# A change to a kernel

A Trainium2 kernel in Tile. Each change is traced through the code before it is run; then its result is given, and at the end why.

## The inputs

From the reference program:

~~~python
D_MODEL = 1024
BATCH = 1
SEQ = 256
DEPTH = 1
D_RNN = 1024
RNN_BLOCKS = 16
RNN_BW = D_RNN // RNN_BLOCKS
CONV_W = 4
LRU_C = 8.0
N_HEADS = 16
N_KV = 4
HEAD_DIM = 64
GROUP = N_HEADS // N_KV
WINDOW = 128
BLOCK_Q = 128
Q_DIM = N_HEADS * HEAD_DIM
KV_DIM = N_KV * HEAD_DIM
N_EXPERTS = 32
TOP_K = 4
D_FF = 1024
SWIGLU_LIMIT = 7.0
SWIGLU_ALPHA = 1.702
MOE_BLOCK = 128
EPS = 1e-6
SPLITS = (D_RNN, D_RNN, Q_DIM, KV_DIM, KV_DIM, D_MODEL, D_MODEL)
D_IN = sum(SPLITS)
kernel_name = "hybrid_rglru_swa_sink_moe_block"
_drawn_inputs = setup_inputs
def setup_inputs(seed: int = 0) -> dict:
    key = jax.random.key(seed)
    ks = jax.random.split(key, 24)
    f32 = jnp.float32
    L = DEPTH
    def nrm(k, shape, scale):
        return jax.random.normal(k, shape, f32) * scale
    def gain(k, shape):
        return 1.0 + 0.05 * jax.random.normal(k, shape, f32)
    u = jax.random.uniform(ks[12], (L, D_RNN), f32, 0.9, 0.999)
    sig = u ** (1.0 / LRU_C)
    rg_lambda = jnp.log(sig) - jnp.log1p(-sig)
    return {
        "x": nrm(ks[0], (BATCH, SEQ, D_MODEL), 1.0),
        "c": nrm(ks[1], (BATCH, D_MODEL), 1.0),
        "w_ada": nrm(ks[2], (L, D_MODEL, 6 * D_MODEL), 0.5 * D_MODEL ** -0.5),
        "b_ada": nrm(ks[3], (L, 6 * D_MODEL), 0.02),
        "norm_pre_mix": gain(ks[4], (L, D_MODEL)),
        "norm_post_mix": gain(ks[5], (L, D_MODEL)),
        "norm_pre_ffn": gain(ks[6], (L, D_MODEL)),
        "norm_post_ffn": gain(ks[7], (L, D_MODEL)),
        "w_in": nrm(ks[8], (L, D_MODEL, D_IN), D_MODEL ** -0.5),
        "b_in": nrm(ks[9], (L, D_IN), 0.02),
        "conv_w": nrm(ks[10], (L, CONV_W, D_RNN), CONV_W ** -0.5),
        "conv_b": nrm(ks[11], (L, D_RNN), 0.02),
        "rg_w_a": nrm(ks[13], (L, RNN_BLOCKS, RNN_BW, RNN_BW), RNN_BW ** -0.5),
        "rg_b_a": nrm(ks[14], (L, D_RNN), 0.02),
        "rg_w_x": nrm(ks[15], (L, RNN_BLOCKS, RNN_BW, RNN_BW), RNN_BW ** -0.5),
        "rg_b_x": nrm(ks[16], (L, D_RNN), 0.02),
        "rg_lambda": rg_lambda,
        "attn_sinks": nrm(ks[17], (L, N_HEADS), 0.5),
        "w_o_rnn": nrm(ks[18], (L, D_RNN, D_MODEL), D_RNN ** -0.5),
        "w_o_attn": nrm(ks[19], (L, Q_DIM, D_MODEL), Q_DIM ** -0.5),
        "w_out": nrm(ks[20], (L, D_MODEL, D_MODEL), D_MODEL ** -0.5),
        "router_w": nrm(ks[21], (L, D_MODEL, N_EXPERTS), D_MODEL ** -0.5),
        "router_b": nrm(ks[22], (L, N_EXPERTS), 0.01),
        "moe_w1": nrm(jax.random.fold_in(ks[23], 0), (L, N_EXPERTS, D_MODEL, 2 * D_FF), D_MODEL ** -0.5),
        "moe_b1": nrm(jax.random.fold_in(ks[23], 1), (L, N_EXPERTS, 2 * D_FF), 0.02),
        "moe_w2": nrm(jax.random.fold_in(ks[23], 2), (L, N_EXPERTS, D_FF, D_MODEL), D_FF ** -0.5),
        "moe_b2": nrm(jax.random.fold_in(ks[23], 3), (L, N_EXPERTS, D_MODEL), 0.02),
    }
def setup_inputs(seed=0):
    import zlib
    import numpy as np
    out = dict(_drawn_inputs(seed))
    spreads = {}
    factors = {'norm_post_ffn': 4.123,
     'rg_b_a': 8.0,
     'rg_b_x': 8.0,
     'attn_sinks': 4.331,
     'router_b': 3.359,
     'moe_b1': 8.0,
     'moe_b2': 8.0}
    for name, (base, spread) in spreads.items():
        noise = np.random.default_rng([zlib.crc32(name.encode()), seed]).standard_normal(out[name].shape)
        drawn = base * np.exp(spread * noise) if base else spread * noise
        out[name] = __import__('jax').numpy.asarray(drawn.astype(out[name].dtype))
    for name, factor in factors.items():
        out[name] = (out[name] * factor).astype(out[name].dtype)
    return out
~~~

## The kernel

This version passes the check below. Parts that the changes do not touch are left out, as marked.

~~~python
import math
from contextlib import ExitStack
import concourse.bass as bass
import concourse.tile as tile
from concourse import mybir
from concourse._compat import with_exitstack
F32 = mybir.dt.float32
F32R = mybir.dt.float32r
I32 = mybir.dt.int32
AF = mybir.ActivationFunctionType
OP = mybir.AluOpType
AX = mybir.AxisListType
ENG = mybir.EngineType
P = 128
D = 1024
S = 256
KC = D // P
NH = 16
E = 32
CAP = 64
ROUNDS = ((0, CAP), (64, 32), (96, 64), (160, 64), (224, 32))
# ... lines 22 to 28 stand in the diff
NEG = -1.0e30
PLAN = {0: ('', 'g0 s1'), 1: ('', 'h0 c1 s0 c0'), 2: ('A', 'g1 m1 A'), 3: ('R1 A M00 m0', 'h1 A R0 X00'), 4: ('d1 M01', 's3 X01'), 5: ('d0 M02', 'X02 E00 D0 A M10 A'), 6: ('', 'M11 N00 X10 M12'), 7: ('E01 s2 X11 N01', 'X12 T000 A'), 8: ('P00 T010', 'E10 c2 A T011'), 9: ('P01 m2', 'N10 c3 E11'), 10: ('', 'N11 D1 g3 q0 q1 S0 T100'), 11: ('P10 A T110', 'R2 T111 g2 m3'), 12: ('R3 P11', 'h2 A'), 13: ('S1', 'h3 d2 D2 d3 D3 A'), 14: ('', 'q2 S2 q3 y0 S3'), 15: ('A y2', ''), 16: ('y1', 'A'), 17: ('', 'A y3'), 19: ('', 'A A')}
ISSUE = {-1: 'wwaww', 0: 'aw', 2: 'w', 5: 'a', 8: 'aw', 11: 'w', 14: 'aa', 19: 'aw', 21: 'w', 22: 'aw', 28: 'w', 29: 'w', 31: 'w', 33: 'a', 36: 'aa', 37: 'aw', 42: 'w', 43: 'wawwa', 49: 'w', 50: 'w', 52: 'awa', 54: 'w', 60: 'w', 64: 'e', 69: 'ww', 71: 'e', 72: 'e', 74: 'e', 76: 'eee'}
BIG = 3.0e38
VEC = {}
_o = 0
for _n, _w in (("b_ada", 48), ("n_pre_mix", 8), ("n_post_mix", 8), ("n_pre_ffn", 8), ("n_post_ffn", 8),
               ("b_xr", 8), ("b_gr", 8), ("b_q", 8), ("b_k", 2), ("b_ga_r", 8), ("b_ga_a", 8),
               ("cw0", 8), ("cw1", 8), ("cw2", 8), ("cw3", 8), ("cb", 8), ("rba", 8), ("rbx", 8), ("lam", 8)):
    VEC[_n] = (_o, _w)
# ... lines 39 to 43 left out
def tile_hybrid_block(ctx: ExitStack, tc: tile.TileContext, x_in, c, vecs, rows, w_ada, w_g1, w_qk, w_v, w_gate,
                      w_bd, w_or, w_oa, w_o, w_router, w1, b1, w2, b2, out):
    nc = tc.nc
    consts = ctx.enter_context(tc.tile_pool(name="consts", bufs=1))
    big = ctx.enter_context(tc.tile_pool(name="big", bufs=1))
    ring = ctx.enter_context(tc.tile_pool(name="ring", bufs=RING))
    sm = ctx.enter_context(tc.tile_pool(name="sm", bufs=2))
    psum = ctx.enter_context(tc.tile_pool(name="psum", bufs=1, space=bass.MemoryType.PSUM))
    before_experts = ExitStack()
    tmp = before_experts.enter_context(tc.tile_pool(name="tmp", bufs=5))
    ctx.enter_context(tc.manual_schedule())
    def wtile(src, shape, queue=nc.sync):
        t = ring.tile([P] + list(shape), F32, name="w", tag="w")
        queue.dma_start(out=t, in_=src)
        return t
    def rtile(shape, name):
        return ring.tile([P] + list(shape), F32, name=name, tag="w")
    def t2(shape=(512,), parts=P, name="t2"):
        return tmp.tile([parts] + list(shape), F32, name=name, tag="t2")
    def bank(tag, shape=(512,), parts=P):
        return psum.tile([parts] + list(shape), F32, name="bank_" + tag, tag=tag, bufs={"p": 3, "a": 5}[tag])
    x = big.tile([P, 2, D], F32, name="x", tag="x")
    cs = rtile((2, D), "cs")
    cb, sc_ = cs[:, 0], cs[:, 1]
    nc.sync.dma_start(out=cb, in_=bass.AP(tensor=c.tensor, offset=c.offset, ap=[[0, P], [1, D]]))
    for t in range(2):
        nc.sync.dma_start(out=x[:, t], in_=x_in[:, t])
    wada = [ring.tile([P, 2, D], F32, name="w", tag="w")]
    for n in range(2):
        nc.sync.dma_start(out=wada[0][:, n], in_=w_ada[0, :, n])
    vec = tmp.tile([P, NVEC], F32, name="vec", bufs=1)
    nc.scalar.dma_start(out=vec, in_=vecs)
    def v(name, j=None):
        o, w = VEC[name]
        return vec[:, o:o + w] if j is None else vec[:, o + j:o + j + 1]
    small = consts.tile([P, 8], F32, name="small")
    eps, warm, ssq, nv, den_g = [small[:, i:j] for i, j in ((0, 1), (1, 2), (2, 4), (4, 6), (6, 8))]
    nc.vector.memset(eps, EPS)
    zero = t2((512,), name="zero")
    nc.vector.memset(zero, 0.0)
    b = bank("p")
    for _ in range(WARM):
        nc.tensor.matmul(b, zero[:, :P], zero, start=True, stop=True)
    diff = t2((P,), name="diff")
    nc.gpsimd.iota(diff, pattern=[[1, P]], base=0, channel_multiplier=-1, allow_small_or_imprecise_dtypes=True)
    ident = consts.tile([P, P], F32, name="ident")
    nc.vector.tensor_scalar(ident, diff, 0.0, None, op0=OP.is_equal)
    iota = consts.tile([P, S], F32, name="iota")
    nc.gpsimd.iota(iota, pattern=[[1, S]], base=0, channel_multiplier=0, allow_small_or_imprecise_dtypes=True)
    nd = t2((P + S,), name="nd")
    nd0, nd1 = nd[:, :P], nd[:, P:]
    nc.gpsimd.iota(nd0, pattern=[[1, P]], base=0, channel_multiplier=-1, allow_small_or_imprecise_dtypes=True)
    nc.gpsimd.affine_select(out=nd0, in_=nd0, pattern=[[-1, P]], compare_op=OP.is_ge, fill=NEG, base=0,
                            channel_multiplier=1)
    nc.gpsimd.iota(nd1, pattern=[[1, S]], base=-P, channel_multiplier=-1, allow_small_or_imprecise_dtypes=True)
    nc.gpsimd.affine_select(out=nd1, in_=nd1, pattern=[[-1, S]], compare_op=OP.is_ge, fill=NEG, base=P,
                            channel_multiplier=1)
    nc.gpsimd.affine_select(out=nd1, in_=nd1, pattern=[[1, S]], compare_op=OP.is_ge, fill=NEG, base=-1,
                            channel_multiplier=-1)
# ... lines 103 to 105 left out
    lt = consts.tile([P, 4, 8], F32, name="lt")
    ada = consts.tile([P, 48], F32, name="ada")
    junk = rtile((2, D), "junk")
    nc.scalar.activation(junk[:, 0], x[:, 0], AF.Square, accum_out=ssq[:, 0:1])
    nc.vector.scalar_tensor_tensor(junk[:, 1], x[:, 1], 1.0, x[:, 1], op0=OP.mult, op1=OP.mult,
                                   accum_out=ssq[:, 1:2])
    def ada_dot(wt, n, j):
        nc.vector.scalar_tensor_tensor(wt[:, n], wt[:, n], 1.0, sc_, op0=OP.mult, op1=OP.mult,
                                       accum_out=ada[:, j:j + 1])
    rt = sm.tile([P, 2], F32, name="rs")
    nc.scalar.activation(rt, ssq, AF.Sqrt, bias=eps, scale=1.0 / D)
    nc.vector.reciprocal(rt, rt)
    xn = rtile((2, D), "xn")
    nc.scalar.activation(xn[:, 0], x[:, 0], AF.Copy, scale=rt[:, 0:1])
    nc.vector.tensor_scalar(xn[:, 1], x[:, 1], rt[:, 1:2], None, op0=OP.mult)
    ada_dot(wada[0], 0, 0)
    xnT = rtile((KC, S), "xnT")
    for i in range(4):
        b = bank("a", (2, S))
        for n in range(2):
            for t in range(2):
                nc.tensor.transpose(b[:, n, t * P:(t + 1) * P], xn[:, t, (2 * i + n) * P:(2 * i + n + 1) * P], ident)
        nc.scalar.activation(xnT[:, 2 * i:2 * i + 2], b, AF.Copy)
# ... lines 129 to 131 left out
    scb = consts.tile([P, KC], F32, name="scb")
    ada_dot(wada[0], 1, 8)
    o_, _ = VEC["b_ada"]
    nc.vector.tensor_scalar(scb, vec[:, o_ + 8:o_ + 16], 1.0, None, op0=OP.add)
    hT = {}
    am = consts.tile([P, 2, KC], F32, name="am")
    xr = big.tile([P, KC, S + 3], F32, name="xr", tag="A")
    nc.vector.memset(xr[:, :, 0:3], 0.0)
    def split(w, pool=True, mid=lambda: None):
        hi, lo = [ring.tile([P, 2 * D], F32R, name=n_, tag="w") for n_ in ("hi", "lo")]
        parts = []
        for h in range(2):
            c_ = slice(h * D, (h + 1) * D)
            nc.scalar.activation(hi[:, c_], w[:, c_], AF.Copy)
            if h == 0:
                mid()
            (nc.gpsimd if h and pool else nc.vector).tensor_tensor(lo[:, c_], w[:, c_], hi[:, c_], op=OP.subtract)
            parts.append((hi[:, c_], lo[:, c_]))
        return parts
    THREE = ((0, 0), (0, 1), (1, 0))
    def mm3(o, w, z, start, stop, **kw):
        for i, (m, n) in enumerate(THREE):
            nc.tensor.matmul(o, w[m], z[n], start=start and i == 0, stop=stop and i == 2, **kw)
    hTh = big.tile([P, KC, S], F32R, name="hTh", tag="h")
    hTl = ring.tile([P, KC, S], F32R, name="hTl", tag="w")
    def split_h(k):
        nc.scalar.activation(hTh[:, k], hT[k], AF.Copy)
        nc.vector.tensor_tensor(hTl[:, k], hT[k], hTh[:, k], op=OP.subtract)
    def lru_scales():
        z, q, p = lt[:, 0], lt[:, 1], lt[:, 2]
        nc.vector.tensor_scalar(q, z, 2.0, None, op0=OP.add)
# ... lines 163 to 166 left out
        for n in (15, 13, 11, 9, 7, 5, 3):
            nc.vector.scalar_tensor_tensor(p, p, 1.0 / n, q, op0=OP.add, op1=OP.mult)
        nc.vector.scalar_tensor_tensor(p, p, 1.0, z, op0=OP.add, op1=OP.mult)
# ... lines 170 to 177 left out
    for k in range(KC):
# ... lines 179 to 194 left out
        if k < PLAIN:
            for f in range(16):
                nc.tensor.matmul(g1(f), wt[:, f * P:(f + 1) * P], hT[k], start=k == 0 and f % 2 == 0, stop=False,
                                 skip_group_check=True)
# ... lines 199 to 214 left out
    def mm_pair(w, z, mid, late=False):
        b = bank("p", (2, S))
        turns = [(n, i, k) for n in range(2) for i in range(3) for k in range(KC)]
        if late:
            turns.sort(key=lambda t: t[2])
        for j, (n, i, k) in enumerate(turns):
# ... lines 221 to 223 left out
            nc.tensor.matmul(b[:, n], w[n][m][:, k * P:(k + 1) * P], z[l][:, k],
                             start=k == 0 and i == 0 and (n == 0 or not late), stop=k == KC - 1 and i == 2,
                             skip_group_check=True)
# ... lines 227 to 284 left out
    def rnn_gates(u, bb):
        _, r_, i_, a_ = unit(u)
# ... lines 287 to 323 left out
    def y_parts(u):
        c_ = slice(2 * u, 2 * u + 2)
        y = gr[:, c_]
        if not yr:
            yr.extend(ring.tile([P, KC, S], F32R, name="yr", tag="w") for _ in range(2))
# ... lines 329 to 334 left out
    def att_mm(pr, st):
        blk, gs = STEPS[st]
        n = P * (blk + 1)
        bb = [bank("a", (len(gs), n)) for _ in range(2)]
# ... lines 339 to 368 left out
    def att_exp(pr, half):
        if half == 0:
            nc.scalar.activation(ess[pr], ess[pr], AF.Exp)
        for blk, gs in STEPS:
            t = att_tile(pr, half, blk, gs[0])
            for i, g in enumerate(gs):
                h = half * 4 + g
                nc.scalar.activation(t[:, i], t[:, i], AF.Exp, bias=nms[pr][:, blk, h:h + 1],
                                     accum_out=dens[pr][:, blk, h:h + 1])
    def att_norm(pr, half):
        den = dens[pr][:, :, half * 4:half * 4 + 4]
        nc.vector.tensor_tensor(den, den, ess[pr][:, :, half * 4:half * 4 + 4], op=OP.add)
        nc.vector.reciprocal(den, den)
        for blk, gs in STEPS:
            t = att_tile(pr, half, blk, gs[0])
            nc.gpsimd.tensor_tensor(t, t, den[:, blk, gs[0]:gs[0] + len(gs), None].to_broadcast(list(t.shape)),
                                    op=OP.mult)
    pTs = {}
    def att_turn(pr, blk, kbs):
        for kb in kbs:
            for half in range(2):
                b = bank("a", (4, P))
                for g in range(4):
                    t = att_tile(pr, half, blk, 0 if blk == 0 else g // 2 * 2)
                    gi = g if blk == 0 else g % 2
                    nc.tensor.transpose(b[:, g], t[:, gi, kb * P:(kb + 1) * P], ident)
                pT = pTs[kb, half] = t2((4, P))
                if half == 0:
                    nc.scalar.activation(pT, b, AF.Copy)
                else:
                    nc.vector.tensor_copy(pT, b)
    def att_apply(pr, blk):
        o = bank("a", (4, P))
# ... lines 402 to 406 left out
        if not ya:
            ya.append(big.tile([P, KC, S], F32R, name="ya", tag="q"))
            ya.append(ring.tile([P, KC, S], F32R, name="ya", tag="w"))
        hi, lo = [t[:, pr * 4:pr * 4 + 4, blk * P:(blk + 1) * P] for t in ya]
        nc.scalar.activation(hi, o, AF.Copy)
        nc.vector.tensor_tensor(lo, o, hi, op=OP.subtract)
# ... lines 413 to 415 left out
    order = [(E // 2 + i) % E for i in range(E)]
    w_in_, whl, w1_first = {}, {}, []
    rest = [*range(8, 12), *range(16, 20), *range(12, 16), *range(20, 24)]
    order_a = list(rest)
    assert "".join(ISSUE.values()).count("w") == NW and "".join(ISSUE.values()).count("a") == len(rest)
    def issue(point):
        for kind in ISSUE.get(point, ""):
            if kind == "e":
                w1_first.append(wtile(w1[order[0], len(w1_first)], (2 * D,)))
            elif kind == "a":
                m = order_a[len(late)]
                late[m] = wtile(w_ada[m], (2, D))
# ... lines 428 to 446 left out
    row = tmp.tile([P, NROW], F32, name="row", bufs=1)
    nc.sync.dma_start(out=cb, in_=w_bd)
    nc.sync.dma_start(out=row, in_=bass.AP(tensor=rows.tensor, offset=rows.offset, ap=[[0, P], [1, NROW]]))
    rw = tmp.tile([P, KC, E], F32, name="rw", bufs=1)
# ... lines 451 to 457 left out
    def run(tasks):
        for task in tasks.split():
            kind, n = task[0], [int(z) for z in task[1:]]
            if kind == "A":
                ada_run(rest.pop(0))
# ... lines 463 to 472 left out
            else:
                {"s": conv_start, "c": conv, "g": gelu, "h": gelu2, "d": decay, "D": decay2, "q": mult_sqrt, "S": scan,
                 "y": y_parts, "E": att_exp, "N": att_norm, "P": att_apply}[kind](*n)
    mgp = []
    def merge_a(i, b):
        c_ = slice(2 * i, 2 * i + 2)
        nc.vector.scalar_tensor_tensor(mg[:, c_], mgate[0][:, c_], 1.0, b, op0=OP.add, op1=OP.mult)
    def merge_r(i, b):
        if not mgp:
            mgp.extend(big.tile([P, KC, S], F32R, name="mgp", tag=tag) for tag in ("sgr", "gr"))
        c_ = slice(2 * i, 2 * i + 2)
        t = t2((2, S))
        nc.vector.scalar_tensor_tensor(t, mgate[1][:, c_], 1.0, b, op0=OP.add, op1=OP.mult)
        nc.vector.tensor_tensor(mg[:, c_], mg[:, c_], t, op=OP.add)
        nc.scalar.activation(mgp[0][:, c_], mg[:, c_], AF.Copy)
        nc.vector.tensor_tensor(mgp[1][:, c_], mg[:, c_], mgp[0][:, c_], op=OP.subtract)
# ... lines 489 to 491 left out
    for i in range(22):
        if i == 14:
            mg = big.tile([P, KC, S], F32, name="mg", tag="h")
        mid, after = PLAN.get(i, ("", ""))
        step(i, evac[i], lambda: run(mid))
        if i == 0:
            for f in range(8):
                b_ = g1b[4 + f // 2][:, (f % 2) * S:(f % 2 + 1) * S]
                nc.vector.tensor_scalar(gr[:, f], b_, v("b_gr", f), None, op0=OP.add)
        run(after)
    nc.vector.tensor_tensor(ada[:, 16:48], ada[:, 16:48], vec[:, o_ + 16:o_ + 48], op=OP.add)
    gm, a2, gf, sh2 = ada[:, 16:24], ada[:, 32:40], ada[:, 40:48], ada[:, 24:32]
    nc.vector.tensor_tensor(gm, gm, v("n_post_mix"), op=OP.mult)
    nc.vector.scalar_tensor_tensor(a2, a2, 1.0, v("n_pre_ffn"), op0=OP.add, op1=OP.mult)
    nc.vector.tensor_tensor(gf, gf, v("n_post_ffn"), op=OP.mult)
    def spread(dst, col):
        for i in range(2):
            b = bank("p")
            for n in range(4):
                k = 4 * i + n
                nc.tensor.transpose(b[:, n * P:(n + 1) * P], col[:, k:k + 1].to_broadcast([P, P]), ident)
            nc.scalar.activation(dst(i), b, AF.Copy)
    rws = big.tile([P, 2, D], F32, name="rws", tag="h")
# ... lines 515 to 528 stand in the diff
    top = consts.tile([P, 2, 8], F32, name="top")
    mk = consts.tile([P, 2, E + 4], F32, name="mk")
    gate = consts.tile([P, 2, E], F32, name="gate")
    gslot = consts.tile([P, 4], F32, name="gslot")
    mask = consts.tile([P, 2, E], F32, name="mask")
    pos = consts.tile([P, 2, E], F32, name="pos")
    sums = consts.tile([P, 2, 4], F32, name="sums")
    cnt = consts.tile([1, E], I32, name="cnt")
    mixb = {(t, h): bank("a") for t in range(2) for h in range(2)}
    def halves(h):
        return slice(h * 512, (h + 1) * 512)
    def w_out(t, ks):
        for h in range(2):
            for k in ks:
# ... lines 543 to 545 left out
    def square(src, t, i):
        j = t2()
        nc.scalar.activation(j, src, AF.Square, accum_out=sums[:, t, i:i + 1])
    def first_half(t, i, e=EPS):
        part = sm.tile([P, 1], F32, name="part")
        nc.vector.tensor_scalar(part, sums[:, t, i:i + 1], 1.0 / D, e, op0=OP.mult, op1=OP.add)
        return part
    def rstd2(t, i, part=None):
        part = first_half(t, i) if part is None else part
        r = sm.tile([P, 1], F32, name="rs2")
        nc.scalar.activation(r, sums[:, t, i + 1:i + 2], AF.Sqrt, bias=part, scale=1.0 / D)
        nc.vector.reciprocal(r, r)
        return r
    def residual(t, mid=lambda: None):
        m = [t2() for _ in range(2)]
# ... lines 561 to 567 left out
        for h in range(2):
            s = halves(h)
            nc.vector.scalar_tensor_tensor(x[:, t, s], m[h], r, x[:, t, s], op0=OP.mult, op1=OP.add)
            square(x[:, t, s], t, 2 + h)
        for h in range(2):
            s = halves(h)
            nc.vector.tensor_tensor(ht[:, t, s], x[:, t, s], rws[:, 1, s], op=OP.mult)
# ... lines 575 to 577 left out
    def norm2(t, part, mid=lambda: None):
        mid()
        r = rstd2(t, 2, part)
        nc.vector.tensor_scalar(ht[:, t, halves(0)], ht[:, t, halves(0)], r, None, op0=OP.mult)
        nc.scalar.activation(ht[:, t, halves(1)], ht[:, t, halves(1)], AF.Copy, scale=r)
    def turn_h2(t):
        for h in range(2):
            b = bank("p", (4, P))
            for n in range(4):
                nc.tensor.transpose(b[:, n], ht[:, t, (4 * h + n) * P:(4 * h + n + 1) * P], ident)
            if h == 0:
                nc.vector.tensor_copy(h2T[:, t, 0:4], b)
            else:
                nc.scalar.activation(h2T[:, t, 4:8], b, AF.Copy)
    def shifts():
        b = bank("p", (E,))
        for k in range(KC):
            nc.tensor.matmul(b, sh2[:, k:k + 1].to_broadcast([P, P]), rw[:, k], start=k == 0, stop=k == KC - 1)
        nc.vector.tensor_tensor(row[:, 272:304], row[:, 272:304], b, op=OP.add)
    def logits(t):
        lb = bank("p", (E,))
# ... lines 599 to 601 left out
    def choose(t, lb):
        nc.vector.tensor_tensor(lg[:, t, :E], lb, row[:, 272:304], op=OP.add)
        nc.vector.max(out=top[:, t], in_=lg[:, t, :E])
        nc.vector.memset(top[:, t, 4:8], -BIG)
        nc.vector.match_replace(out=mk[:, t], in_to_replace=top[:, t], in_values=lg[:, t], imm_value=BIG)
        nc.vector.tensor_scalar(mask[:, t], mk[:, t, :E], 1.0e38, None, op0=OP.is_ge)
    def number(t):
        pb = bank("p", (E,))
# ... lines 610 to 612 left out
        nc.vector.scalar_tensor_tensor(pos[:, t], pb, 1.0, mask[:, t], op0=OP.add, op1=OP.mult)
        nc.vector.tensor_scalar(pos[:, t], pos[:, t], -1.0, None, op0=OP.add)
    def weigh():
        nc.vector.tensor_scalar(nv, top[:, :, 0], -1.0, None, op0=OP.mult)
        for t in range(2):
            nc.scalar.activation(gate[:, t], lg[:, t, :E], AF.Exp, bias=nv[:, t:t + 1])
        for t in range(2):
            nc.vector.scalar_tensor_tensor(gate[:, t], gate[:, t], 1.0, mask[:, t], op0=OP.mult, op1=OP.mult,
                                           accum_out=den_g[:, t:t + 1])
        nc.vector.reciprocal(den_g, den_g)
# ... lines 623 to 634 stand in the diff
        xg, pms = xgs[b]
        if ps is None:
# ... lines 637 to 646 stand in the diff
                nc.scalar.activation(xg[:, f].rearrange("p e s -> p (e s)"), ps[:, n], AF.Identity, bias=sh2[:, f:f + 1])
        return ps
    for i in range(22, 26):
        step(i, None)
        if i < 24:
            for t in range(2):
                w_out(t, range(2 * i - 44, 2 * i - 42))
        if i == 22:
            shifts()
            spread(lambda i: rws[:, 0, halves(i)], gm)
# ... lines 657 to 659 left out
    def keep_warm(n):
        for _ in range(n):
            nc.tensor.matmul(warm_b, ident, rws[:, 0, halves(0)], start=True, stop=True)
    b0 = order[0] // 4
    pm0 = t2((2, 4, CAP))
# ... lines 665 to 669 left out
    warm_b = bank("a")
# ... lines 671 to 680 left out
    pss = [gather(b0, i, (0,), bank("a", (2, 4 * CAP))) for i in range(2)]
    choose(1, lb)
    number(1)
    pss += [gather(b0, i, (0,), bank("a", (2, 4 * CAP))) for i in range(2, 4)]
    slots(b0, 1, pm0[:, 1])
    xgs[b0] = (big.tile([P, KC, 4, CAP], F32, name="xg", tag="A" if b0 % 2 else "gr"), pm0)
    gather(b0, 0, (1,), pss[0])
    nb = bank("p", (E,), 1)
    for t in range(2):
        nc.tensor.matmul(nb, ones[:, 0:1], mask[:, t], start=t == 0, stop=t == 1)
    nc.vector.tensor_copy(cnt, nb)
    at_end = sorted(order[:AGAIN] + order[-2:])
    assert at_end == list(range(at_end[0], at_end[0] + AGAIN + 2))
    most = consts.tile([1, 1], I32, name="most")
# ... lines 695 to 714 stand in the diff
        xg = t3("aT", (j_, q_, w))
        nc.vector.tensor_tensor(xg, turned(xs).rearrange("p j (q s) -> p j q s", q=q_),
# ... lines 717 to 732 stand in the diff
                    nc.tensor.matmul(o[q * w:(q + 1) * w, :n_], xk(k), w1t[k][:, c0:c0 + n_], start=k == 0,
                                     stop=k == KC - 1)
        return bb
    def swiglu(bb, r=0):
        n_ = shape(r)[3]
        g, l = [b[:, :n_] for b in bb]
        gl, s, li = t3("gl", (n_,)), t3("ys", (n_,)), t3("aT" if r else "li", (n_,))
        nc.vector.tensor_scalar(gl, g, LIMIT, None, op0=OP.min)
        nc.scalar.activation(s, gl, AF.Sigmoid, scale=ALPHA)
        nc.vector.tensor_scalar(li, l, LIMIT, -LIMIT, op0=OP.min, op1=OP.max)
        nc.vector.scalar_tensor_tensor(li, li, 1.0, gl, op0=OP.add, op1=OP.mult)
        nc.vector.tensor_tensor(li, li, s, op=OP.mult)
        return li
    def turned(li):
        n = li.shape[-1] // P
        ps = bank("p", (n, P))
        for j in range(n):
            nc.tensor.transpose(ps[:, j], li[:, j * P:(j + 1) * P], ident)
        return ps
    def turn(li, aT):
# ... lines 753 to 764 stand in the diff
        for t in range(2):
# ... lines 766 to 777 stand in the diff
        for k in ks:
            lhs = aT[:, k % j_, k // j_ * w:(k // j_ + 1) * w]
# ... lines 780 to 807 stand in the diff
                b = bank("p")
                nc.tensor.matmul(b, gT[:E, t * P:(t + 1) * P], b2s[h], start=True, stop=True)
                nc.scalar.activation(ff[:, t, halves(h)], b, AF.Copy)
    engines = [ENG.PE, ENG.Activation, ENG.DVE]
    def more(n, r, body):
        with tc.If(n > ROUNDS[r][0]):
            body(r)
            if r + 1 < len(ROUNDS):
                more(n, r + 1, body)
    def w1_load(e, spaces=()):
        ts = w1_first if e == order[0] else []
        for k in range(len(ts), KC):
            if k < KC - len(spaces):
                ts.append(wtile(w1[e, k], (2 * D,)))
            else:
                t = big.tile([P, 2 * D], F32, name="w", tag=spaces[k - KC])
                nc.sync.dma_start(out=t, in_=w1[e, k])
                ts.append(t)
        return ts
    def w2_load(e):
        ts = [wtile(w2[e, k], (2, D)) for k in range(3 if e == order[-1] else 4)]
        if e == order[-1]:
            ts.append(rtile((2, D), "w"))
            for i in range(2):
                nc.sync.dma_start(out=ts[3][:, i], in_=w2[e, 3, :, i])
        return ts
    def first_more(e, r, w1t):
        if r == 1 and not shared:
            spare[:] = [bank("a"), bank("a")]
        x1 = gather1(e, r)
        first(e, lambda k: x1[:, k % x1.shape[1], k // x1.shape[1]], w1t, bb=spare, r=r)
        turn(swiglu(spare, r), held[e % 2, r])
    def second_more(e, r, w2t):
        G = spots(e, marks(e, r), 1)
        combine(G, second(held[e % 2, r], w2t, G, y=shared[0] if shared else None, r=r), r)
    held, act, num, w1ts, w2ts, spare, shared = {}, {}, {}, {}, {}, [], []
    e = order[0]
    w1ts[e] = w1_load(e)
    bb = None
    xk = lambda e: lambda k: xgs[e // 4][0][:, k, e % 4]
    gather(b0, 1, (1,), pss[1])
    bb = first(e, xk(e), w1ts[e], range(0, 2))
    gather(b0, 2, (1,), pss[2])
    bb = first(e, xk(e), w1ts[e], range(2, 4), bb)
    gather(b0, 3, (1,), pss[3])
    bb = first(e, xk(e), w1ts[e], range(4, 8), bb)
    weigh()
    act[e] = swiglu(bb)
# ... lines 856 to 883 stand in the diff
            bias2(gT)
            halls = [big.tile([P, 4, P], F32, name="held", tag=tag) for tag in "kv"]
            hall = big.tile([P, 4, 4, P], F32, name="held", tag="sgr")
            halls += [hall[:, i] for i in range(4)]
# ... lines 888 to 905 stand in the diff
    with tc.If(some > CAP):
        spare[:] = [bank("a"), bank("a")]
        shared.append(bank("a"))
        note(e)
        more(num[e], 1, lambda r: first_more(e, r, w1ts[e]))
        flat = w1ts[e]
        wt = [w.rearrange("p (a b) -> p a b", a=2) for w in flat[:4]]
        for f in order[:AGAIN]:
            again = nc.values_load(cnt[:, f:f + 1], engines=every, min_val=0, max_val=S,
                                   skip_runtime_bounds_check_because="a count of the tokens")
            with tc.If(again > CAP):
                for k in range(KC):
                    nc.scalar.dma_start(out=flat[k], in_=w1[f, k])
                first_more(f, 1, flat)
                more(again, 2, lambda r: first_more(f, r, flat))
                for k in range(4):
                    nc.scalar.dma_start(out=wt[k], in_=w2[f, k])
                second_more(f, 1, wt)
                more(again, 2, lambda r: second_more(f, r, wt))
        more(num[p_], 1, lambda r: second_more(p_, r, w2ts[p_]))
        more(num[e], 1, lambda r: second_more(e, r, w2ts[e]))
    act[e] = swiglu(bb)
    nc.scalar.activation(warm, eps, AF.Sqrt)
    y = second(aT_p, w2ts[p_], Gs[0], range(0, 2), bank("p"))
    aT_e = t3("aT", (4, P))
    turn(act[e], aT_e)
    y = second(aT_p, w2ts[p_], Gs[0], range(2, 4), y)
    fb = {(t, h): bank("a") for t in range(2) for h in range(2)}
    for (t, h), b in fb.items():
        nc.tensor.matmul(b, ident, ff[:, t, halves(h)], start=True, stop=False, skip_group_check=True)
    def combine_last(G, ys, stop):
        for i, t, h in ((0, 0, 0), (0, 0, 1), (0, 1, 0), (1, 0, 0), (1, 0, 1), (0, 1, 1), (1, 1, 0), (1, 1, 1)):
            qs = slice(h * CAP, (h + 1) * CAP)
            nc.tensor.matmul(fb[t, h], G[0][qs, t * P:(t + 1) * P], ys[i][qs], start=False, stop=stop and i == 1,
                             skip_group_check=True)
    ys = second(aT_p, w2ts[p_], Gs[0], range(4, 8), y)
    y = second(aT_e, w2ts[e], Gs[1], range(0, 2), bank("p"))
    combine_last(Gs[0], ys, False)
    combine_last(Gs[1], second(aT_e, w2ts[e], Gs[1], range(2, 8), y), True)
    os, junk = [rtile((2, 2, 512), n_) for n_ in ("os", "junk")]
    def out_square(t, h):
        nc.scalar.activation(junk[:, t, h], fb[t, h], AF.Square, accum_out=sums[:, t, h:h + 1])
    def out_gain(t, h):
        nc.vector.tensor_tensor(os[:, t, h], fb[t, h], gfr[:, h], op=OP.mult)
    def out_add(t, h, r, vector=True):
        o = os[:, t, h]
        if vector:
            nc.vector.scalar_tensor_tensor(o, o, r, x[:, t, halves(h)], op0=OP.mult, op1=OP.add)
        else:
            nc.scalar.activation(o, o, AF.Copy, scale=r)
            nc.gpsimd.tensor_tensor(o, o, x[:, t, halves(h)], op=OP.add)
# ... lines 957 to 973 left out
def kernel(**inputs):
    import numpy as np
    import concourse.bacc as bacc
# ... lines 977 to 986 left out
    cut = np.cumsum([0, D, D, D, 256, 256, D, D])
# ... lines 988 to 990 left out
    def pairs(w):
        n = w.shape[1] // 256
        return w.reshape(KC, P, n, 2, P).transpose(2, 1, 3, 0, 4)
    ada_order = [j for k in range(8) for j in (k, 8 + k)] + list(range(16, 48))
    w_ada = a["w_ada"].T.reshape(48, P, D)[ada_order].reshape(24, 2, P, D).transpose(0, 2, 1, 3)
# ... lines 996 to 1000 left out
    bd = np.stack([a[n].reshape(KC, 2, 64, 64).transpose(1, 2, 0, 3).reshape(P, KC, 64)
                   for n in ("rg_w_a", "rg_w_x")], axis=1).reshape(P, D)
    apart = lambda z: np.concatenate([z[..., 0::2], z[..., 1::2]], axis=-1)
    arrays = {
        "x": a["x"].reshape(2, P, D).transpose(1, 0, 2),
# ... lines 1006 to 1011 left out
        "w_v": wi[4].reshape(KC, P, S).transpose(1, 0, 2),
        "w_gate": np.concatenate([pairs(wi[6]), pairs(wi[5])], axis=0),
        "w_bd": bd,
        "w_or": pairs(a["w_o_rnn"]),
        "w_oa": pairs(a["w_o_attn"][perm]),
        "w_o": a["w_out"].reshape(4, 2, P, D).transpose(0, 2, 1, 3).reshape(4, P, 2 * D),
        "w_router": a["router_w"].reshape(KC, P, E).transpose(1, 0, 2),
        "w1": apart(a["moe_w1"]).reshape(E, KC, P, 2 * D),
        "b1": apart(a["moe_b1"]).reshape(4 * E, 512),
        "w2": a["moe_w2"].reshape(E, 4, 2, P, D).transpose(0, 1, 3, 2, 4),
# ... lines 1022 to 1028 stand in the diff
        tile_hybrid_block(tc, *args)
    r = run_bass_kernel_spmd(nc, [arrays], core_ids=[0])
    return r.results[0]["out_0_dram"][None]
~~~

## The check

Each version is built for the chip and then run in the instruction-level simulator with its race detector on. The run must end, and the outputs must be finite and agree with the reference within bounds. A version can fail by a data race, a semaphore race, a deadlock, NaN or inf, wrong values, a read of memory that it has not written, or a refusal by the build. The simulator fills memory that was never written with NaN and refuses most reads of bytes that still belong to an earlier tile. Tile gives a tile its slot at its first write; tiles of one tag take their slots in the order in which the code first writes them, while other ready work may be reordered; a deadlock over slots is found when the kernel is built.

## Change 1, to the kernel above

~~~diff
--- before.py
+++ after.py
@@ -22,7 +22,7 @@
 EPS = 1e-6
 LIMIT = 7.0
 ALPHA = 1.702
-RING = 17
+RING = 18
 WARM = 5
 KW = (2, 2, 1)
 AGAIN = 6
@@ -515,14 +515,27 @@
     b2s = [big.tile([E, 512], F32, name="b2s", tag=tag) for tag in ("k", "v")]
     for i in range(2):
         nc.scalar.dma_start(out=b2s[i], in_=b2[:, i * 512:(i + 1) * 512])
-    b1s = consts.tile([P, 512], F32, name="b1s")
-    nc.scalar.dma_start(out=b1s, in_=b1)
+    b1t, b1r = [t2() for _ in range(2)], consts.tile([P, 2, 512], F32R, name="b1r")
+    for h in range(2):
+        for i in range(2):
+            nc.scalar.dma_start(out=b1t[h][64 * i:64 * i + 64], in_=b1[64 * h:64 * h + 64])
+    sel = consts.tile([P, 64], F32R, name="sel")
+    nc.vector.tensor_tensor(sel, ident[:, 0:64], ident[:, 64:128], op=OP.add)
+    sel2 = consts.tile([64, E], F32R, name="sel2")
+    nc.vector.tensor_tensor(sel2, ident[:64, 0:E], ident[:64, E:2 * E], op=OP.add)
+    slot = consts.tile([P, 2], F32, name="slot")
+    nc.gpsimd.iota(slot[:, 0:1], pattern=[[0, 1]], base=0, channel_multiplier=1, allow_small_or_imprecise_dtypes=True)
+    nc.vector.tensor_scalar(slot[:, 1:2], slot[:, 0:1], float(CAP), -float(CAP), op0=OP.is_ge, op1=OP.mult)
+    nc.vector.tensor_tensor(slot[:, 0:1], slot[:, 0:1], slot[:, 1:2], op=OP.add)
+    for h in range(2):
+        nc.scalar.activation(b1r[:, h], b1t[h], AF.Copy)
+        nc.vector.tensor_tensor(b1r[64:, h], b1t[h][64:], b1r[64:, h], op=OP.subtract)
     counts_ = t2((2, P), name="before")
     before, ones = counts_[:, 0], counts_[:, 1]
     nc.gpsimd.iota(before, pattern=[[1, P]], base=0, channel_multiplier=-1, allow_small_or_imprecise_dtypes=True)
     nc.vector.tensor_scalar(before, before, 0.0, None, op0=OP.is_gt)
     nc.vector.memset(ones, 1.0)
-    ht = big.tile([P, 2, D], F32, name="ht", tag="q")
+    ht = rtile((2, D), "ht")
     h2T = big.tile([P, 2, KC, P], F32, name="h2T", tag="A")
     lg = consts.tile([P, 2, E + 4], F32, name="lg")
     nc.gpsimd.memset(lg[:, :, E:], -BIG)
@@ -623,12 +636,20 @@
         for t in range(2):
             nc.vector.tensor_scalar(gate[:, t], gate[:, t], den_g[:, t:t + 1], None, op0=OP.mult)
     xgs = {}
+    hts = []
+    def split_tokens():
+        hth = big.tile([P, 2, D], F32R, name="hth", tag="q")
+        htl = ring.tile([P, 2, D], F32R, name="htl", tag="w")
+        for t in range(2):
+            nc.scalar.activation(hth[:, t], ht[:, t], AF.Copy)
+            nc.gpsimd.tensor_tensor(htl[:, t], ht[:, t], hth[:, t], op=OP.subtract)
+        hts.extend((hth, htl))
     def slots(b, t, out):
         nc.vector.tensor_tensor(out, iota[:, None, 0:CAP].to_broadcast([P, 4, CAP]),
                                 pos[:, t, 4 * b:4 * b + 4, None].to_broadcast([P, 4, CAP]), op=OP.is_equal)
     def gather(b, i, ts=range(2), ps=None):
         if b not in xgs:
-            pms = t3("pm", (2, 4, CAP))
+            pms = t3("pm", (2, 4, CAP), F32R)
             for t in range(2):
                 slots(b, t, pms[:, t])
             xgs[b] = (big.tile([P, KC, 4, CAP], F32, name="xg", tag="A" if b % 2 else "gr"), pms)
@@ -637,10 +658,12 @@
             ps = bank("p", (2, 4 * CAP))
         for n in range(2):
             f = 2 * i + n
+            parts = hts or [ht]
             for t in ts:
-                nc.tensor.matmul(ps[:, n], ht[:, t, f * P:(f + 1) * P], pms[:, t].rearrange("p a b -> p (a b)"),
-                                 start=t == 0 and n == 0 if len(ts) == 1 else t == 0, stop=t == 1,
-                                 skip_group_check=len(ts) == 1)
+                for j, z in enumerate(parts):
+                    nc.tensor.matmul(ps[:, n], z[:, t, f * P:(f + 1) * P], pms[:, t].rearrange("p a b -> p (a b)"),
+                                     start=t == 0 and n == 0 if len(ts) == 1 else t == 0 and j == 0,
+                                     stop=t == 1 and j == len(parts) - 1, skip_group_check=len(ts) == 1)
         if ts[-1] == 1:
             for n in range(2):
                 f = 2 * i + n
@@ -695,20 +718,22 @@
     nc.vector.tensor_reduce(most, cnt[:, at_end[0]:at_end[-1] + 1], axis=AX.X, op=OP.max)
     before_experts.close()
     tmp2 = ctx.enter_context(tc.tile_pool(name="tmp2", bufs=1))
-    def t3(tag, shape=(512,)):
-        return tmp2.tile([P] + list(shape), F32, name=tag, tag=tag, bufs=1)
+    def t3(tag, shape=(512,), dtype=F32):
+        return tmp2.tile([P] + list(shape), dtype, name=tag, tag=tag, bufs=1)
     def shape(r):
         s0, w = ROUNDS[r]
         return s0, w, P // w, D // (P // w)
     def gather1(e, r):
         s0, w, q_, n_ = shape(r)
-        pms = t3("gl", (2, w))
+        pms = t3("gl", (2, w), F32R)
         for t in range(2):
             nc.vector.tensor_scalar(pms[:, t], iota[:, s0:s0 + w], pos[:, t, e:e + 1], None, op0=OP.is_equal)
         ps = bank("p", (n_,))
         for t in range(2):
             for q in range(q_):
-                nc.tensor.matmul(ps[q * w:(q + 1) * w], pms[:, t], ht[:, t, q * n_:(q + 1) * n_], start=t == 0, stop=t == 1)
+                for j, z in enumerate(hts):
+                    nc.tensor.matmul(ps[q * w:(q + 1) * w], pms[:, t], z[:, t, q * n_:(q + 1) * n_],
+                                     start=t == 0 and j == 0, stop=t == 1 and j == 1)
         xs = t3("ys", (n_,))
         nc.scalar.activation(xs, ps, AF.Copy)
         j_ = n_ // P
@@ -717,16 +742,27 @@
                                 sh2.rearrange("p (q j) -> p j q", q=q_)[:, :, :, None].to_broadcast([P, j_, q_, w]),
                                 op=OP.add)
         return xg
+    picks = {}
+    def pick(e):
+        picks[e] = tmp2.tile([P, 2, 2, CAP], F32R, name="pick", tag="pick", bufs=2)
+        nc.gpsimd.tensor_copy(picks[e].rearrange("p a b s -> p (a b) s"),
+                              sel[:, 4 * e % 64:4 * e % 64 + 4, None].to_broadcast([P, 4, CAP]))
     def first(e, xk, w1t, ks=range(KC), bb=None, r=0):
         _, w, q_, n_ = shape(r)
         bb = bb or (bank("a"), bank("a"))
+        if e not in picks:
+            pick(e)
         for k in ks:
             if k == KC - 1:
                 for i, o in enumerate(bb):
+                    c0, rows_ = (4 * e + 2 * i) % 64, b1r[:, e // 16]
+                    if w == CAP:
+                        nc.tensor.matmul(o, picks[e][:, i].rearrange("p a b -> p (a b)"), rows_, start=False, stop=False)
+                        continue
                     for q in range(q_):
-                        c0 = 4 * e + 2 * i + q * n_ // 512
-                        nc.tensor.matmul(o[q * w:(q + 1) * w, :n_], ident[:, c0:c0 + 1].to_broadcast([P, w]),
-                                         b1s[:, q * n_ % 512:q * n_ % 512 + n_], start=False, stop=False)
+                        nc.tensor.matmul(o[q * w:(q + 1) * w, :n_],
+                                         sel[:, c0 + q // 2:c0 + q // 2 + 1].bitcast(F32).to_broadcast([P, w]),
+                                         rows_[:, q % 2 * n_:q % 2 * n_ + n_].bitcast(F32), start=False, stop=False)
             for i, o in enumerate(bb):
                 for q in range(q_):
                     c0 = i * D + q * n_
@@ -753,12 +789,12 @@
         nc.scalar.activation(aT, turned(li), AF.Copy)
     def marks(e, r):
         s0, w, q_, _ = shape(r)
-        pg = t3("gl" if r else "pg", (2, q_, w))
+        pg = t3("gl", (2, q_, w))
         for t in range(2):
             nc.vector.tensor_scalar(pg[:, t], iota[:, None, s0:s0 + w].to_broadcast([P, q_, w]), pos[:, t, e:e + 1], None,
                                     op0=OP.is_equal)
         return pg
-    def spots(e, pg, i=0, G=None):
+    def spots(e, pg, i=1, G=None):
         ps = bank("p", (S + 1,))
         for t in range(2):
             nc.tensor.transpose(ps[:, t * P:(t + 1) * P], pg[:, t].rearrange("p a b -> p (a b)"), ident)
@@ -766,12 +802,12 @@
             nc.tensor.matmul(ps[:, S:], pg[:, t].rearrange("p a b -> p (a b)"), gate[:, t, e:e + 1], start=t == 0,
                              stop=t == 1)
         if G is None:
-            G = tmp2.tile([P, S], F32R, name="G", tag=("G", "G1")[i], bufs=1)
+            G = tmp2.tile([P, S], F32R, name="G", tag="G1", bufs=1)
         g = gslot[:, i:i + 1]
         nc.scalar.activation(G, ps[:, :S], AF.Copy)
         nc.scalar.activation(g, ps[:, S:], AF.Copy)
         return G, g
-    def second(aT, w2t, G, ks=range(KC), y=None, r=0):
+    def second(aT, w2t, G, ks=range(KC), y=None, r=0, raw=False):
         _, w, q_, n_ = shape(r)
         y = y or bank("a")
         j_ = n_ // P
@@ -780,28 +816,49 @@
             for q in range(q_):
                 nc.tensor.matmul(y[q * w:(q + 1) * w, :n_], lhs, w2t[k // 2][:, k % 2, q * n_:(q + 1) * n_],
                                  start=k == 0, stop=k == KC - 1)
-        if ks[-1] < KC - 1:
-            return y
+        return y if ks[-1] < KC - 1 or raw else second_out(y, G, r)
+    def second_out(y, G, r=0):
+        n_ = shape(r)[3]
         hi, lo = [tmp2.tile([P, n_], F32R, name="ys", tag=tag, bufs=1) for tag in ("ys", "gl")]
         nc.scalar.activation(hi, y[:, :n_], AF.Copy, scale=G[1])
         nc.vector.scalar_tensor_tensor(lo, y[:, :n_], G[1], hi, op0=OP.mult, op1=OP.subtract)
         return hi, lo
-    def combine(G, ys, r=0):
+    def combine(G, ys, r=0, ts=range(2)):
         _, w, q_, n_ = shape(r)
-        for t in range(2):
-            for q in range(q_):
-                b, qs = bank("p", (n_,)), slice(q * w, (q + 1) * w)
+        for t in ts:
+            for q0 in range(0, q_, 2):
+                b = {q: bank("p", (n_,)) for q in (q0, q0 + 1)}
                 for i in (1, 0):
-                    nc.tensor.matmul(b, G[0][qs, t * P:(t + 1) * P], ys[i][qs], start=i == 1, stop=i == 0)
-                d = ff[:, t, q * n_:(q + 1) * n_]
-                nc.vector.tensor_tensor(d, d, b, op=OP.add)
-    def gates_turned():
-        ps = bank("p", (S,), E)
-        for t in range(2):
-            nc.tensor.transpose(ps[:, t * P:(t + 1) * P], gate[:, t], ident)
+                    for q in b:
+                        qs = slice(q * w, (q + 1) * w)
+                        nc.tensor.matmul(b[q], G[0][qs, t * P:(t + 1) * P], ys[i][qs], start=i == 1, stop=i == 0)
+                for q in b:
+                    d = ff[:, t, q * n_:(q + 1) * n_]
+                    nc.vector.tensor_tensor(d, d, b[q], op=OP.add)
+    bt = consts.tile([64, 2, S], F32R, name="bt")
+    def rows_turned():
+        ps = bank("p", (2, S), 64)
+        for i, z in enumerate((pos, gate)):
+            for t in range(2):
+                z2 = t3("gl", (2, E))
+                nc.vector.tensor_copy(z2, z[:, t, None, :].to_broadcast([P, 2, E]))
+                nc.tensor.transpose(ps[:, i, t * P:(t + 1) * P], z2.rearrange("p a b -> p (a b)"), ident)
         gT = t3("pm", (S,))
-        nc.vector.tensor_copy(gT[:E], ps)
+        nc.vector.tensor_copy(gT[:E], ps[:E, 1])
+        nc.scalar.activation(bt, ps, AF.Copy)
+        nc.vector.tensor_tensor(bt[E:, 1], ps[E:, 1], bt[E:, 1], op=OP.subtract)
+        nc.vector.tensor_scalar(bt[E:, 0], ps[E:, 0], 0.0, None, op0=OP.mult)
         return gT
+    def spots0(e, i=0, G=None):
+        ps = bank("p", (2, S))
+        nc.tensor.matmul(ps, sel2[:, e:e + 1].to_broadcast([64, P]), bt, start=True, stop=True)
+        if G is None:
+            G = tmp2.tile([P, S], F32R, name="G", tag="G", bufs=1)
+        g = gslot[:, i:i + 1]
+        nc.vector.tensor_scalar(G, ps[:, 0], slot[:, 0:1], None, op0=OP.is_equal)
+        nc.vector.scalar_tensor_tensor(t3("pg", (S,)), G, 1.0, ps[:, 1], op0=OP.mult, op1=OP.mult,
+                                       accum_out=g)
+        return G, g
     def bias2(gT):
         for t in range(2):
             for h in range(2):
@@ -856,28 +913,35 @@
     def note(e):
         num[e] = nc.values_load(cnt[:, e:e + 1], engines=engines, min_val=0, max_val=S,
                                 skip_runtime_bounds_check_because="a count of the tokens")
+    rest = lambda: None
     for n in range(1, E - 1):
         p_, e = order[n - 1], order[n]
         if n == 1:
-            gT = gates_turned()
+            gT = rows_turned()
+            split_tokens()
         w1ts[e] = w1_load(e, ("sgr", "h", "A") if n == 1 else ())
         if n == E - 2:
-            bb = first(e, xk(e), w1ts[e], range(0, 4))
+            bb = first(e, xk(e), w1ts[e], range(0, 1))
+            rest()
+            bb = first(e, xk(e), w1ts[e], range(1, 4), bb)
             tail = rtile((2048,), "tail")
             gfr = tail[:, :D].rearrange("p (a b) -> p a b", a=2)
             spread(lambda i: gfr[:, i], gf)
             Gt = tmp2.tile([P, 2, S], F32R, name="G", tag="pm", bufs=1)
-            Gs = [spots(f, marks(f, 0), 2 + i, Gt[:, i]) for i, f in enumerate(order[-2:])]
+            Gs = [spots0(f, 2 + i, Gt[:, i]) for i, f in enumerate(order[-2:])]
             aT_p = tail[:, D:D + 512].rearrange("p (a b) -> p a b", a=4)
-        bb = first(e, xk(e), w1ts[e], range(4, 8), bb) if n == E - 2 else first(e, xk(e), w1ts[e])
+            bb = first(e, xk(e), w1ts[e], range(4, 8), bb)
+        else:
+            bb = first(e, xk(e), w1ts[e], range(0, 1))
+            rest()
+            bb = first(e, xk(e), w1ts[e], range(1, 8), bb)
         if n >= AGAIN:
             note(e)
             more(num[e], 1, lambda r: first_more(e, r, w1ts[e]))
         w2ts[p_] = w2_load(p_)
-        pg = marks(p_, 0)
         aT = t3("aT", (4, P))
         turn(act[p_], aT)
-        G = spots(p_, pg)
+        G = spots0(p_)
         act[e] = swiglu(bb)
         if n == 1:
             ff = big.tile([P, 2, D], F32, name="ff", tag="h")
@@ -888,18 +952,22 @@
             for i in range(2):
                 held.update({(i, 2): halls[i], (i, 3): halls[2 + i], (i, 1): halls[4 + i][:, 0:2],
                              (i, 4): halls[4 + i][:, 2:4]})
+        y = second(aT, w2ts[p_], G, raw=True)
         if n > AGAIN:
             more(num[p_], 1, lambda r: second_more(p_, r, w2ts[p_]))
-        ys = second(aT, w2ts[p_], G)
+        ys = second_out(y, G)
         if n < E - 4:
             for i in (0, 1) if n == 1 else (n % 4,):
                 gather(order[n - n % 4 + 4] // 4, i)
         if n == E - 2:
             turn(act[e], aT_p)
-        combine(G, ys)
+        combine(G, ys, ts=(0,))
+        rest = lambda G=G, ys=ys: combine(G, ys, ts=(1,))
     p_, e = order[-2:]
     w1ts[e], w2ts[p_], w2ts[e] = w1_load(e), w2_load(p_), w2_load(e)
-    bb = first(e, xk(e), w1ts[e])
+    bb = first(e, xk(e), w1ts[e], range(0, 1))
+    rest()
+    bb = first(e, xk(e), w1ts[e], range(1, 8), bb)
     every = engines + [ENG.SP]
     some = nc.values_load(most, engines=every, min_val=0, max_val=S,
                           skip_runtime_bounds_check_because="a count of the tokens")
@@ -1022,7 +1090,7 @@
         "b2": a["moe_b2"],
     }
     arrays = {f"in_{k}_dram": np.ascontiguousarray(z) for k, z in arrays.items()}
-    nc = bacc.Bacc("TRN2", target_bir_lowering=False, num_devices=1)
+    nc = bacc.Bacc("TRN2", target_bir_lowering=False, num_devices=1, dynamic_dma_scratch_size=2048)
     args = [nc.dram_tensor(k, z.shape, F32, kind="ExternalInput").ap() for k, z in arrays.items()]
     args.append(nc.dram_tensor("out_0_dram", (S, D), F32, kind="ExternalOutput").ap())
     with tile.TileContext(nc) as tc:
~~~

### Trace

1. Inventory, in diff order.
- RING 17 to 18.
- `b1s` becomes two `t2` tiles `b1t` plus `b1r` [P,2,512] F32R; new consts `sel`, `sel2`, `slot`.
- `ht` moves from big tag "q" to the ring tag "w".
- `split_tokens` makes `hth` (tag "q") and `htl` (ring). `gather` and `gather1` loop over the parts with F32R `pms`.
- `picks`/`pick` with tag "pick", bufs=2, and the bias matmul in `first` rewritten.
- `marks` always uses "gl"; `spots` always uses "G1" and gslot column 1.
- `second` is split into `second` and `second_out`; `combine` takes `ts` and pairs "p" banks.
- `gates_turned` becomes `rows_turned` with `bt`; `spots0` is new.
- The expert loop defers `combine(ts=(1,))` through `rest`.
- The DMA scratch size becomes 2048.

2. Bias rows. `b1` is (128, 512). For h=1, rows 64..127 land on partitions 0..63 and again on 64..127. `b1r[:, h]` is the rounded copy, and `b1r[64:, h]` becomes b1t minus that rounding. `sel[p, c]` is 1 when p % 64 == c. A matmul with column c sums high plus low of row 64h+c. For e=17, i=1, q=1: 4e+2i+q = 71, h = 1, column (68+2)%64+1 = 7, and 64+7 = 71. It matches. Width 32: q=3 gives column c0+1 and offset 256, as the old q*n_//512 and q*n_%512 did. Values are right.

3. The start partitions of the new partial operands: `b1r[64:]` with `b1t[h][64:]`, and `bt[E:]` with `ps[E:]`. Each pair starts alike, 64 and 32, and `ps` is in PSUM while `bt` is in SBUF. Two SBUF inputs in different quadrants do not occur. `bt[E:, 0]` writes zeros and is finite, since `pos` is. No GpSimd instruction added touches PSUM: `pick` reads `sel`, and `htl` reads `ht` and `hth`.

4. Is `hts` filled before each reader? The first gathers (`pss`, and `gather(b0, 0..3, (1,), ...)`) run before n == 1, so `parts = hts or [ht]` is `[ht]` with F32 `pm0`. `split_tokens()` runs at n == 1 ahead of that trip's `gather(order[4] // 4, i)`, whose `pms` is F32R like the parts. `gather1` first runs at n = 6. Start flags: with ts = range(2), t=0,j=0 starts and t=1,j=1 stops. With f32 parts of length one the old flags result. Closed.

5. `spots0`. `sel2[p, e]` picks partitions e and e+32 of `bt`; column 0 gives pos + 0, and column 1 gives gate high plus low. `slot[:, 0]` is p for p < 64 and p − 64 above. G[p, s] is 1 where pos equals p % 64, and the accumulated product is the gate. Unchosen tokens have pos −1, which matches no slot. pos stays within −1..255, small integers.

6. The deferred combine. For n=1, `rest` is the empty lambda. At its end `combine(ts=(0,))` runs and `rest` captures that G and ys by default arguments. At n=2, `first(range(0,1))`, then `rest()`, then everything writing tags "gl", "ys" or "G" again (`spots0`, `swiglu`, `second_out`). No new first write of those tags stands before `rest()`. At n = E−2 `rest()` precedes `tail` and `Gs`. The last `rest()` precedes the `some` block. Banks: `y` in "a" stays across `second_more`, which asks for another in each of its four rounds; `bb` has been read by `swiglu`, so 5 suffice. That ordering holds.

7. Life of `picks`. `picks[e] = tmp2.tile([P, 2, 2, CAP], F32R, name="pick", tag="pick", bufs=2)` is written once per expert, since `if e not in picks: pick(e)`. Nothing removes an entry. Order is 16, 17, 18, ...: first(16) writes slot one, first(17) slot two, first(18) needs a third tile, hence the release of 16's or 17's. Who still reads 16's?

8. Readers after the loop. In `with tc.If(some > CAP)`, `for f in order[:AGAIN]` covers 16..21. `first_more(f, 1, flat)` is ROUNDS[1] = (64, 32), w = 32, which takes the `sel` bitcast path and reads no pick. Then `more(again, 2, lambda r: first_more(f, r, flat))` builds r = 2: ROUNDS[2] = (96, 64), w = 64 = CAP. There `if w == CAP:` issues `nc.tensor.matmul(o, picks[e][:, i]...)` with e = f = 16. Since 16 is already in `picks`, `pick(16)` is not called again, and the matmul names the tile written about thirty experts earlier. r = 3 does the same.

9. Does a closed condition spare it? `tc.If` is a run-time branch; its body is traced at build time whatever the counts are. So the accesses exist in the instruction list. The same holds for 17 through 21: six pick tiles must live from their first use to the end, with two slots.

10. Consequence. A tile's release depends on all of its accessors. Release of pick 16 therefore comes after the matmul in the last If, and so does release of pick 17. The first write of pick 18, at n=2 inside `first(18, ...)`, needs one of them. The bias matmul of 18 needs that write, and PE's later work, including that If, comes after it in the manual schedule. The wait closes a circle, visible at build. For comparison, loop experts with n ≥ 6 call `first_more` right after their own `first`, so those picks would be free in time; only order[:6] are caught.

11. Remaining: ring pressure. `ht` is last read by `split_tokens`, and `htl` keeps one slot, which RING 18 supplies. The full SBUF sum cannot be formed because parts are left out; scratch shrinks to 2048, making room. `hth` on "q" follows `ya`, whose readers are done before the experts.

12. Weighing. Values, ranks of quadrants and the deferred combine came out consistent. The one fault is the two-slot "pick" tag with the six tiles of `order[:6]` read again in the closing If; it is certain whatever the input and is met while slots are assigned. Were the slot somehow handed over instead, it would show as a read of another tile's bytes, which ranks second. The forecast is a slot deadlock found at build.

Verdict before the run: it deadlocks (chance of passing: 5 in 100).

### Result

The version deadlocked.

~~~text
DeadlockException: Deadlock detected!
Tile pick_3185 (needed by I-3186, InstTensorCopy from kernel.py::748) is waiting for a slot of tag 'pick' (without tag= or offset=, a tile's tag is its name) of pool 'tmp2' (bufs=2); all of that tag's slots are held by pick_2929, pick_3031.
Tile w_3429 (needed by I-3430, InstDMACopy from kernel.py::57) is waiting for a slot of tag 'w' (without tag= or offset=, a tile's tag is its name) of pool 'ring' (bufs=18); all of that tag's slots are held by htl_3008, w_3181, w_3229, w_3231, w_3233, w_3235, w_3298, w_3300, w_3302, w_3304, w_3306, w_3308, w_3310, w_3312, w_3360, w_3362, w_3364, w_3366.
If the tiles on a line above must be live at the same time, raise bufs= for their tag or give some of them another tag.
  line 1096, in kernel: with tile.TileContext(nc) as tc:
~~~

## Trying a fix

Steps 7, 8 and 10 found it: pick_2929 and pick_3031 hold both slots for the closing If, so pick_3185 waits. The w_3429 line likely follows from that stalled bias matmul. Extra rounds must stop reading picks; `sel` serves them without GpSimd work inside the Ifs.

~~~diff
--- before.py
+++ after.py
@@ -757,11 +757,11 @@
                 for i, o in enumerate(bb):
                     c0, rows_ = (4 * e + 2 * i) % 64, b1r[:, e // 16]
-                    if w == CAP:
+                    if r == 0:
                         nc.tensor.matmul(o, picks[e][:, i].rearrange("p a b -> p (a b)"), rows_, start=False, stop=False)
                         continue
                     for q in range(q_):
                         nc.tensor.matmul(o[q * w:(q + 1) * w, :n_],
-                                         sel[:, c0 + q // 2:c0 + q // 2 + 1].bitcast(F32).to_broadcast([P, w]),
-                                         rows_[:, q % 2 * n_:q % 2 * n_ + n_].bitcast(F32), start=False, stop=False)
+                                         sel[:, c0 + q * n_ // 512:c0 + q * n_ // 512 + 1].bitcast(F32).to_broadcast([P, w]),
+                                         rows_[:, q * n_ % 512:q * n_ % 512 + n_].bitcast(F32), start=False, stop=False)
             for i, o in enumerate(bb):
                 for q in range(q_):
~~~

Each pick is now read only by its own round 0, so two slots turn over and the ring moves again. For width 64, n_ is 512: q = 1 takes column c0 + 1 at offset 0; width 32 is unchanged. No tile or bank is added. The remaining risk is a fault that the deadlock hid, such as the 18-slot ring at the tail or the float32r operands; a pass is more likely than not. Chance of passing: 75 in 100.

The patched version was refused by the build.

~~~text
DOES NOT COMPILE: (Matmult: I-3771)Source Kernel "kernel:"File "kernel.py",line 735 [INTERNAL_ERROR] [NCC_IXCG864] ISA check failed
 6# 0x000055B17CFEE59B in bin/walrus_driver
[cut]
~~~

### A second try, on top of the first

The first try's cause was right and its patch closed it: the deadlock is gone and a refusal it hid now shows. Counted from the hunk headers, line 735 is the matmul in `gather1`. Change 1 made `pms` F32R and replaced `ht` by the F32R `hts`, while the output stays `ps[q * w:(q + 1) * w]`: ranges from 32, 64, 96 at width 32, or 64 at width 64. The Trainium skill's PSUM page says that float32r matmuls force `col_grp` to 0xf, all four column groups, and its TensorE page takes the column tile from the output's start partition, so such an output likely fails the cut ISA check. The bias path in `first` already bitcasts for `q`. At these output starts `gather1` needs fp32 operands too; other printed F32R matmuls write from partition 0.

~~~diff
--- before.py
+++ after.py
@@ -726,5 +726,5 @@
     def gather1(e, r):
         s0, w, q_, n_ = shape(r)
-        pms = t3("gl", (2, w), F32R)
+        pms = t3("gl", (2, w))
         for t in range(2):
             nc.vector.tensor_scalar(pms[:, t], iota[:, s0:s0 + w], pos[:, t, e:e + 1], None, op0=OP.is_equal)
@@ -733,5 +733,5 @@
             for q in range(q_):
                 for j, z in enumerate(hts):
-                    nc.tensor.matmul(ps[q * w:(q + 1) * w], pms[:, t], z[:, t, q * n_:(q + 1) * n_],
+                    nc.tensor.matmul(ps[q * w:(q + 1) * w], pms[:, t], z[:, t, q * n_:(q + 1) * n_].bitcast(F32),
                                      start=t == 0 and j == 0, stop=t == 1 and j == 1)
         xs = t3("ys", (n_,))
~~~

Both operands are now fp32, as before change 1, so the column offset is encoded as it was. `pms` holds ones and zeros, and the two parts still sum in fp32 to the token values; sizes and slots stay the same. Later instructions may hold another refusal, and the simulator has not yet judged the deferred combine or the values. A pass is likelier than not. Chance of passing: 80 in 100.

The patched version passed the check.

The pass confirms both repairs together: the slots turn over and the build accepts `gather1` with fp32 operands. The first patch alone had already ended the deadlock, as the refusal that came after it shows; the second was run only on top of it. The first try's "must" was too strict: the message also offers more slots for the tag, which no run tried. The patched version was not run on a chip. The result does not show whether the widths 64 and 32 of the later rounds were executed. The patch cures both faults, giving up float32r in `gather1` and the `picks` path in later rounds of width 64.

## Why change 1 failed

A tile is released only after all its accessors, those in a run-time branch included; this is Tile's rule, and the deadlock message bears it out. Before change 1, the constants `ident` and `b1s` needed no turnover of slots.

The second fault likely rests on the tile position: a matmul that takes all column groups cannot start its output at a later one. The message names the matmul in `gather1` and a failed ISA check, but not the rule. The pass shows that the float32r operands were what the build refused there; that the output's start is the reason is inferred. Before, `ht` and `pms` were fp32, and the build took the same starts.

On a chip. The build stops while the instructions are being ordered, so no program exists and nothing reaches a chip.

The trace in hindsight. The deadlock forecast was right; steps 7 to 10 decided it. Step 12 is false where it calls that the one fault: the build also refused the float32r matmul in `gather1`. Step 4 covered the dtypes and flags of those matmuls, but not where their outputs start, and no step did.

Step 11 rested on left-out lines for the readers of `ya`, and formed no sum for the room that the scratch setting frees. The patched version passed with `RING` at 18 and with `spots0`, `bt` and the deferred `combine` untouched, so these hold for the check's input.

To carry over. When a change keeps tiles of one tag for later reads, list every later reader of each, those in run-time branches included, and compare the tiles still alive with `bufs`. When a change turns matmul operands to float32r, check the start partition of every output they feed.
